# A change to a kernel

A Trainium2 kernel in Tile. Each change is traced through the code before it is run; then its result is given, and at the end why.

## The inputs

From the reference program:

~~~python
D_MODEL = 2048
BATCH = 1
SEQ = 256
DEPTH = 1
DEC_BATCH = 8
DEC_SEQ = 1
PAST_LEN = 2048
PAGE_SIZE = 128
POOL_WINDOWS = (2, 4, 8, 16)
N_POOL_GROUPS = len(POOL_WINDOWS)
POOL_GROUP_DIM = D_MODEL // 8
POOL_DIM = N_POOL_GROUPS * POOL_GROUP_DIM
POOL_BUF = max(POOL_WINDOWS) - 1
GDN_HEAD_DIM = 128
GDN_HEADS = D_MODEL // GDN_HEAD_DIM
GDN_DIM = GDN_HEADS * GDN_HEAD_DIM
QKV_DIM = 3 * GDN_DIM
CONV_WIDTH = 4
CONV_BUF = CONV_WIDTH - 1
CHUNK = 64
D_FF = -(-8 * D_MODEL // (3 * 256)) * 256
PLE_DIM = 256
EPS = 1e-6
POOL_OFF = 0
QKV_OFF = POOL_OFF + POOL_DIM
Z_OFF = QKV_OFF + QKV_DIM
A_OFF = Z_OFF + GDN_DIM
B_OFF = A_OFF + GDN_HEADS
GP_OFF = B_OFF + GDN_HEADS
GG_OFF = GP_OFF + D_MODEL
IN_COLS = GG_OFF + D_MODEL
kernel_name = "pool_gdn_gated_hybrid_step"
_drawn_inputs = setup_inputs
def setup_inputs(seed: int = 0) -> dict:
    key = jax.random.key(seed)
    ks = jax.random.split(key, 24)
    nrm = lambda k, s, sc: jax.random.normal(k, s, jnp.float32) * sc
    L = DEPTH
    u = jax.random.uniform(ks[10], (L, GDN_HEADS), jnp.float32)
    dt = jnp.exp(u * (math.log(0.1) - math.log(1e-3)) + math.log(1e-3))
    return {
        "x_prompt": nrm(ks[0], (BATCH, SEQ, D_MODEL), 1.0),
        "x_sample": nrm(ks[1], (DEC_BATCH, DEC_SEQ, D_MODEL), 1.0),
        "p_prompt": nrm(ks[2], (L, BATCH, SEQ, PLE_DIM), 1.0),
        "p_sample": nrm(ks[3], (L, DEC_BATCH, DEC_SEQ, PLE_DIM), 1.0),
        "state_pool": nrm(ks[4], (L, DEC_BATCH, POOL_BUF, POOL_DIM), 1.0),
        "state_conv": nrm(ks[5], (L, DEC_BATCH, CONV_BUF, QKV_DIM), 1.0),
        "state_ssm": nrm(ks[6], (L, DEC_BATCH, GDN_HEADS, GDN_HEAD_DIM, GDN_HEAD_DIM), 0.1),
        "norm_mix": 1.0 + nrm(ks[7], (L, D_MODEL), 0.02),
        "w_in": nrm(ks[8], (L, D_MODEL, IN_COLS), D_MODEL ** -0.5),
        "pool_w": nrm(ks[9], (L, N_POOL_GROUPS, POOL_GROUP_DIM, POOL_GROUP_DIM), POOL_GROUP_DIM ** -0.5),
        "pool_scale": 1.0 + nrm(ks[11], (L, POOL_DIM), 0.02),
        "conv_w": nrm(ks[12], (L, CONV_WIDTH, QKV_DIM), CONV_WIDTH ** -0.5),
        "a_log": jnp.log(jax.random.uniform(ks[13], (L, GDN_HEADS), jnp.float32, 1.0, 16.0)),
        "dt_bias": dt + jnp.log(-jnp.expm1(-dt)),
        "gdn_norm": 1.0 + nrm(ks[14], (L, GDN_HEAD_DIM), 0.02),
        "w_pool_up": nrm(ks[15], (L, POOL_DIM, D_MODEL), POOL_DIM ** -0.5),
        "w_gdn_up": nrm(ks[16], (L, GDN_DIM, D_MODEL), GDN_DIM ** -0.5),
        "w_o": nrm(ks[17], (L, D_MODEL, D_MODEL), D_MODEL ** -0.5),
        "norm_ffn": 1.0 + nrm(ks[18], (L, D_MODEL), 0.02),
        "w_gate_up": nrm(ks[19], (L, D_MODEL, 2 * D_FF), D_MODEL ** -0.5),
        "w_down": nrm(ks[20], (L, D_FF, D_MODEL), D_FF ** -0.5),
        "w_ple": nrm(ks[21], (L, PLE_DIM, D_MODEL), PLE_DIM ** -0.5),
        "w_ple_gate": nrm(ks[22], (L, D_MODEL, D_MODEL), D_MODEL ** -0.5),
        "norm_final": 1.0 + nrm(ks[23], (D_MODEL,), 0.02),
    }
def setup_inputs(seed=0):
    import zlib
    import numpy as np
    out = dict(_drawn_inputs(seed))
    spreads = {}
    factors = {'pool_scale': 6.626, 'gdn_norm': 8.0, 'norm_ffn': 4.567, 'norm_final': 2.884}
    for name, (base, spread) in spreads.items():
        noise = np.random.default_rng([zlib.crc32(name.encode()), seed]).standard_normal(out[name].shape)
        drawn = base * np.exp(spread * noise) if base else spread * noise
        out[name] = __import__('jax').numpy.asarray(drawn.astype(out[name].dtype))
    for name, factor in factors.items():
        out[name] = (out[name] * factor).astype(out[name].dtype)
    return out
~~~

## The kernel

This version passes the check below. Parts that the changes do not touch are left out, as marked.

~~~python
from contextlib import ExitStack
import concourse.bass as bass
import concourse.tile as tile
from concourse import mybir
from concourse.masks import make_identity
from concourse._compat import with_exitstack
F32 = mybir.dt.float32
F32R = mybir.dt.float32r
AF = mybir.ActivationFunctionType
ALU = mybir.AluOpType
AX = mybir.AxisListType
P = 128
W1, W2, W3 = 6, 3, 7
WA, WB, WC, WD = 4, 5, 6, 2
TP = 256
NS = 8
NT = TP + NS
D = 2048
KT = D // P
H = 16
HD = 128
DFF = 5632
EPS = 1e-6
WIN = (2, 4, 8, 16)
KB = 2
NL = 4
J0 = 1
XC = ((0,256),(256,512),(512,1024),(1024,1536),(1536,2048))
NP = 1
PA = ('DVE', 'Activation', 'Pool')
PINS = [PA, PA, (), (), (), (), (), ()]
GH = 4
def bc(ap, shape):
    return ap.broadcast_to(shape)
class Step:
    def __init__(self, ctx, tc, ins, outs):
        self.ctx, self.tc, self.nc = ctx, tc, tc.nc
        self.i, self.o = ins, outs
        nc = self.nc
        ps = bass.MemoryType.PSUM
        self.cp = ctx.enter_context(tc.tile_pool(name="cp", bufs=1))
        self.big = ctx.enter_context(tc.tile_pool(name="big", bufs=6))
        self.wp = ctx.enter_context(tc.tile_pool(name="wp", bufs=4))
        self.ev = ctx.enter_context(tc.tile_pool(name="ev", bufs=4))
        self.accp = ctx.enter_context(tc.tile_pool(name="accp", bufs=5, space=ps))
        self.psp = ctx.enter_context(tc.tile_pool(name="psp", bufs=3, space=ps))
        self.dp = ctx.enter_context(tc.tile_pool(name="dp", bufs=2, space=bass.MemoryType.DRAM))
# ... lines 48 to 61 left out
    def pin(self, n0):
        ins = self.nc.cur_bb.bb.instructions
        for k in range(n0, len(ins)):
            e = ins[k].engine
            if str(e).split(".")[-1] in self.pins:
                for j in range(k - 1, -1, -1):
                    if ins[j].engine == e:
                        self.tc.add_manual_dep(ins[k], ins[j].name, mybir.DependencyInfo(
                            mybir.DependencyClass.NoSync, mybir.DependencyReason.DATA), reason="order")
                        break
    def step(self, gen):
        n0 = len(self.nc.cur_bb.bb.instructions)
        c = next(gen, None)
        self.pin(n0)
        if c is None:
            return True, 0
        if c > 0:
            self.budget -= c
            return False, 0
        return False, int(-c)
    def tick(self):
        self.budget = min(self.budget + self.rate, 2 * self.rate)
        for lane in list(self.lanes):
            lane[1] -= 1
            if lane[1] > 0:
                continue
            done, lane[1] = self.step(lane[0])
            if done:
                self.lanes.remove(lane)
        if self.post and self.budget > 0:
            cost, fn = self.post.pop(0)
            n0 = len(self.nc.cur_bb.bb.instructions)
            fn()
            self.pin(n0)
            self.budget -= cost
        if self.wait > 0:
            self.wait -= 1
        while self.main and self.budget > 0 and not self.wait:
            done, self.wait = self.step(self.main[0])
            if done:
                self.main.pop(0)
    def lane(self, gen):
        self.lanes.append([gen, 0])
    def drain(self):
        while self.post or self.lanes or self.main:
            self.budget = 1e9
            if self.post:
                self.post.pop(0)[1]()
            for lane in list(self.lanes):
                if self.step(lane[0])[0]:
                    self.lanes.remove(lane)
            if self.main and self.step(self.main[0])[0]:
                self.main.pop(0)
        self.budget, self.wait = 0.0, 0
    def e4(self, name, dt=F32):
        return self.ev.tile([P, 4 * NT], dt, tag="e4", name=self.nm(name))
    def e1(self, name, w=NT):
        return self.ev.tile([P, 16 + NT], F32, tag="e1", name=self.nm(name), bufs=8)[:, :w]
    def nm(self, s):
        self.n += 1
        return f"{s}_{self.n}"
    def B(self, name, dt=F32):
        return self.big.tile([P, KT * NT], dt, tag="B", name=self.nm(name))
    def B3(self, name, dt=F32):
        return self.B(name, dt).rearrange("p (k t) -> p k t", t=NT)
    def L3(self, name):
        return self.late.tile([P, KT, NT], F32R, tag="L", name=self.nm(name), bufs=1)
    def ps(self, name):
        return self.psp.tile([P, 512], F32, tag="ps", name=self.nm(name))
    def add(self, out, a, b, eng=None):
        (eng or self.nc.vector).tensor_tensor(out=out, in0=a, in1=b, op=ALU.add)
    def sub(self, out, a, b, eng=None):
        (eng or self.nc.vector).tensor_tensor(out=out, in0=a, in1=b, op=ALU.subtract)
    def mul(self, out, a, b, eng=None):
        (eng or self.nc.vector).tensor_tensor(out=out, in0=a, in1=b, op=ALU.mult)
    def stt(self, out, a, s, b, op0=ALU.mult, op1=ALU.add):
        self.nc.vector.scalar_tensor_tensor(out=out, in0=a, scalar=s, in1=b, op0=op0, op1=op1)
    def ts(self, out, a, s1, s2=None, op0=ALU.mult, op1=None, eng=None):
        kw = {} if op1 is None else {"op1": op1}
        (eng or self.nc.vector).tensor_scalar(out=out, in0=a, scalar1=s1, scalar2=s2, op0=op0, **kw)
    def act(self, out, a, f, **kw):
        self.nc.scalar.activation(out, a, f, **kw)
    def copy(self, out, a):
        self.nc.scalar.activation(out, a, AF.Copy)
    def scl(self, out, a, s):
        self.nc.scalar.activation(out, a, AF.Identity, scale=s)
    def dma(self, out, in_):
        self.tc.keep_in_program_order(self.nc.sync.dma_start(out, in_))
    def mm(self, out, lhsT, rhs, start=True, stop=True, pin=True):
        ins = self.nc.tensor.matmul(out, lhsT, rhs, start=start, stop=stop)
        if pin:
            self.tc.keep_in_program_order(ins)
    def tr(self, out, in_):
        k = in_.shape[0]
        self.tc.keep_in_program_order(self.nc.tensor.transpose(out=out, in_=in_, identity=self.ident[:k, :k]))
    def split(self, hi, lo, src):
        self.copy(hi, src)
        self.sub(lo, src, hi.bitcast(F32))
    def powr(self, out, in_, e):
        n = in_.shape[1]
        t = self.mhalf if e < 0 else self.phalf
        self.nc.gpsimd.tensor_tensor(out=out, in0=in_, in1=t[: in_.shape[0], :n], op=ALU.pow)
    def stream(self):
        i = self.i
        w_in = i["w_in"][0]
        def cols(src, r0, K, c0, n=512):
            for k in range(0, K, KB):
                yield src, r0 + k, min(KB, K - k), c0, n
        wi = lambda c0: cols(w_in, 0, KT, c0)
        for hg in range(4):
            for part in (1, 0, 2, 3):
                yield from wi(1024 + part * D + hg * 512)
        yield from wi(9248)
        yield from wi(9248 + 512)
        yield from wi(0)
        yield from wi(512)
        yield from wi(9248 + 1024)
        yield from cols(i["pool_w"][0].rearrange("g k n -> (g k) n"), 0, 8, 0, 256)
        for mg in range(4):
            if mg == 3:
                yield from wi(9248 + 1536)
            yield from cols(i["w_pool_up"][0], 0, 8, 512 * mg)
        for mg in range(4):
            yield from wi(11296 + 512 * mg)
            yield from cols(i["w_gdn_up"][0], 0, KT, 512 * mg)
        for mg in range(4):
            yield from cols(i["w_o"][0], 0, KT, 512 * mg)
        for g0, ng in ((0, 4), (4, 4), (8, 3)):
            for g in range(g0, g0 + ng):
                for c0 in (512 * g, DFF + 512 * g):
                    yield from cols(i["w_gate_up"][0], 0, KT, c0)
            for mg in range(4):
                yield from cols(i["w_down"][0], 4 * g0, 4 * ng, 512 * mg)
        for mg in range(4):
            yield from cols(i["w_ple_gate"][0], 0, KT, 512 * mg)
            yield from cols(i["w_ple"][0], 0, 2, 512 * mg)
    def wload(self):
        a = next(self.strm, None)
        if a is None:
            return
        src, k0, nk, c0, n = a
        raw = self.wp.tile([P, KB, 512], F32, tag="wr", name=self.nm("wr"), bufs=3)[:, :nk, :n]
        self.nc.sync.dma_start(raw, src[k0 * P:(k0 + nk) * P, c0:c0 + n].rearrange("(k p) c -> p k c", p=P))
        self.raws.append((raw, nk, n))
    def first(self, n):
        return self.tc.high_priority(offset=n) if n else ExitStack()
    def wsplit(self):
        n0 = len(self.nc.cur_bb.bb.instructions)
        with self.first(self.PW):
            self.wsplit_()
        if self.nsp <= NP:
            self.pin(n0)
        self.LA = min(self.LA + (self.nsp > NL), self.LM)
    def wsplit_(self):
        raw, nk, n = self.raws.pop(0)
        hi = self.wp.tile([P, KB, 512], F32R, tag="wh", name=self.nm("wh"))[:, :nk, :n]
        lo = self.wp.tile([P, KB, 512], F32R, tag="wl", name=self.nm("wl"))[:, :nk, :n]
        self.nsp += 1
        if self.pool_every and self.nsp % self.pool_every == 0:
            self.copy(hi, raw)
            self.sub(lo, raw, hi.bitcast(F32), self.nc.gpsimd)
        else:
            self.split(hi, lo, raw)
        self.pre.append((hi, lo))
    def wblock(self):
        while len(self.pre) < self.LA:
# ... lines 228 to 232 left out
        while len(self.raws) < self.LD:
            n = len(self.raws)
            self.wload()
            if len(self.raws) == n:
                break
        return self.pre.pop(0)
    def gemm(self, K, xh, xl, evac):
        accs = [self.accp.tile([P, 512], F32, tag="acc", name=self.nm("acc"))[:, :NT] for _ in range(4)]
        for k0 in range(0, K, KB):
            nk = min(KB, K - k0)
            wh, wl = self.wblock()
            for m in range(4):
                for kk in range(nk):
                    k = k0 + kk
                    h = wh[:, kk, m * P:(m + 1) * P]
                    l = wl[:, kk, m * P:(m + 1) * P]
                    self.mm(accs[m], h, xh[:, k], start=(k == 0), stop=False, pin=False)
                    self.mm(accs[m], h, xl[:, k], start=False, stop=False, pin=False)
                    self.mm(accs[m], l, xh[:, k], start=False, stop=(k == K - 1), pin=False)
                if k0 + nk == K:
                    with self.first(self.PE_):
                        evac(m, accs[m])
                self.tick()
    def consts(self):
        nc, cp, i = self.nc, self.cp, self.i
        c = lambda shape, name, dt=F32: cp.tile(shape, dt, name=name)
        self.ident = c([P, P], "ident")
        make_identity(nc, self.ident)
        self.ones = c([P, P], "ones")
        nc.vector.memset(self.ones, 1.0)
        self.mhalf = c([P, 64], "mhalf")
        nc.vector.memset(self.mhalf, -0.5)
        self.copy(c([P, 1], "warm"), self.ones[:, 0:1])
    def consts2(self):
        nc, cp, i = self.nc, self.cp, self.i
        c = lambda shape, name, dt=F32: cp.tile(shape, dt, name=name)
# ... lines 269 to 291 left out
    def params_load(self):
        nc, i = self.nc, self.i
        self.nrow = self.cp.tile([16, P], F32, name="nrow")
        self.dma(self.nrow, i["norm_mix"][0].rearrange("(k p) -> k p", p=P))
    def params(self):
        pp = self.ps("prm")
        self.tr(pp[:, :16], self.nrow)
        self.nm_col = self.cp.tile([P, 16], F32, name="nmcol")
        self.nc.vector.tensor_copy(self.nm_col, pp[:, :16])
        self.g_mix = lambda k: self.nm_col[:, k:k + 1]
    def params2(self):
        nc, i = self.nc, self.i
        rows = self.e4("prow")[:41, :P]
        for r, (nm, n) in zip((0, 16, 32, 40), (("norm_ffn", 16), ("norm_final", 16),
                                                ("pool_scale", 8), ("gdn_norm", 1))):
            src = i[nm] if len(i[nm].shape) == 1 else i[nm][0]
            self.dma(rows[r:r + n, :], src.rearrange("(k p) -> k p", p=P))
        yield -8
        pp = self.ps("prm")
        self.tr(pp[:, :41], rows)
        yield -1
        pc = self.cp.tile([P, 41], F32, name="pcol")
        nc.vector.tensor_copy(pc, pp[:, :41])
        self.g_ffn = lambda k: pc[:, k:k + 1]
        self.g_fin = lambda k: pc[:, 16 + k:17 + k]
        self.p_sc = lambda k: pc[:, 32 + k:33 + k]
        self.g_gdn = pc[:, 40:41]
    def conv_load(self):
        nc, i = self.nc, self.i
        self.crow = self.e4("crow")[:96, :2 * P].rearrange("r (j p) -> r j p", j=2)
        for j in range(2):
            self.dma(self.crow[:, j, :], i["conv_w"][0, 2 * j:2 * j + 2].rearrange("i (t p) -> (i t) p", p=P))
    def conv_state(self):
        nc, cp, i, o = self.nc, self.cp, self.i, self.o
# ... lines 326 to 328 left out
        for j in range(2):
            self.tr(cpz[:, j * 96:(j + 1) * 96], self.crow[:, j, :])
        load = lambda r: self.dma(rows[r], st[:, r, :].rearrange("b (t p) -> t b p", p=P))
        rows = [self.e4("crows")[:48, :1024].rearrange("t (b p) -> t b p", b=NS)]
        load(0)
        yield -1
        self.cw = cp.tile([P, 4, 48], F32, name="cw")
        nc.vector.tensor_copy(self.cw.rearrange("p i t -> p (i t)"), cpz[:, :192])
        self.spre = cp.tile([P, 48, NS], F32, name="spre")
        yield -4
        for r in range(3):
            if r < 2:
                rows.append(self.e4("crows")[:48, :1024].rearrange("t (b p) -> t b p", b=NS))
                load(r + 1)
            p = self.ps("cst")[:, :384].rearrange("p (b t) -> p b t", b=NS)
# ... lines 344 to 350 left out
            else:
                tmp = self.e4("cstt")[:, :384].rearrange("p (t b) -> p t b", b=NS)
                self.mul(tmp, pv, w)
                self.add(self.spre, self.spre, tmp)
            if r < 2:
                yield -3
        self.dma(o["conv_s"][0, :, 0:2, :], i["state_conv"][0, :, 1:3, :])
    def load_x(self, between=None):
        nc, i = self.nc, self.i
        x = self.B("x")[:, :2 * D].rearrange("p (b d) -> p b d", b=2)
        xs = [self.e4("xs")[:NS, :1024] for _ in range(2)]
        for n, (c0, c1) in enumerate(XC):
            self.dma(x[:, :, c0:c1], i["x_prompt"][0, :, c0:c1].rearrange("(b p) d -> p b d", p=P))
            if c0 in (0, 1024):
                self.dma(xs[c0 // 1024], i["x_sample"][:, 0, c0:c0 + 1024])
            if between:
                between(n)
        return x, xs
    def xpose(self, x, xs, k):
        t = self.ps("xt")[:, :NT]
        for b in range(2):
            self.tr(t[:, b * P:(b + 1) * P], x[:, b, k * P:(k + 1) * P])
        c = (k % 8) * P
        self.tr(t[:, TP:NT], xs[k // 8][:, c:c + P])
        return t
    def input_norm(self, x, xs):
        nc = self.nc
        ssq = self.cp.tile([P, 3, 4], F32, name="ssq")
        nc.vector.memset(ssq, 0.0)
        self.hh = self.B3("hh", F32R)
        self.hl = self.B3("hl", F32R)
        sqj = self.e4("sqj")
        def tile_(k):
            t = self.xpose(x, xs, k)
            self.scl(self.hh[:, k], t, self.g_mix(k))
            self.stt(self.hl[:, k], t, self.g_mix(k), self.hh[:, k].bitcast(F32), ALU.mult, ALU.subtract)
        def squares(c):
            cs = slice(c * 512, c * 512 + 512)
            self.act(sqj[:, :512], x[:, 0, cs], AF.Square, accum_out=ssq[:, 0, c:c + 1])
            xc = (c % 2) * 512
            self.act(sqj[:NS, :512], xs[c // 2][:, xc:xc + 512], AF.Square, accum_out=ssq[:NS, 2, c:c + 1])
            nc.vector.scalar_tensor_tensor(out=sqj[:, 512:1024], in0=x[:, 1, cs], scalar=1.0, in1=x[:, 1, cs],
                                           op0=ALU.mult, op1=ALU.mult, accum_out=ssq[:, 1, c:c + 1])
        for k in range(2 * J0):
            tile_(k)
        yield -1
        for j in range(J0, 8):
            tile_(2 * j)
            yield -1
            tile_(2 * j + 1)
            yield -1
            if J0 <= j < J0 + 4:
                squares(j - J0)
            if j == 5:
                r = self.cp.tile([P, 3], F32, name="rin")
                nc.vector.tensor_reduce(r, ssq, axis=AX.X, op=ALU.add)
                self.ts(r, r, 1.0 / D, EPS, ALU.mult, ALU.add)
                self.powr(r, r, -0.5)
            if j == 6:
                p = self.spread_rows(r)
            yield -1
            if j == 6:
                self.rx = self.cp.tile([P, NT], F32, name="rx")
                self.copy(self.rx, p)
            yield -1
    def spread_rows(self, r):
        p = self.ps("rb")[:, :NT]
        for b in range(3):
            n = P if b < 2 else NS
            self.mm(p[:, b * P:b * P + n], r[:n, b:b + 1].broadcast_to([n, P]), self.ident[:n, :n])
        return p
    def decays(self):
        nc, cp, i = self.nc, self.cp, self.i
        pool = self.gw
        wv = lambda t: t[:, :KT * 32].rearrange("p (k c) -> p k c", k=KT)
        wab = wv(self.e4("wab"))
        self.dma(wab, i["w_in"][0, :, 9216:9248].rearrange("(k p) c -> p k c", p=P))
        alog = pool.tile([P, H], F32, name="alog", bufs=1)
        dtb = pool.tile([P, H], F32, name="dtb", bufs=1)
        self.dma(alog, i["a_log"][0:1, :].broadcast_to([P, H]))
        self.dma(dtb, i["dt_bias"][0:1, :].broadcast_to([P, H]))
        yield -5
        wabh, wabl = wv(self.e4("wabh", F32R)), wv(self.e4("wabl", F32R))
        self.split(wabh, wabl, wab)
        yield -2
        pa = self.ps("ab")[:32, :NT]
        for k in range(KT):
            self.mm(pa, wabh[:, k], self.hh[:, k], start=(k == 0), stop=False)
            self.mm(pa, wabh[:, k], self.hl[:, k], start=False, stop=False)
            self.mm(pa, wabl[:, k], self.hh[:, k], start=False, stop=(k == KT - 1))
            if k % 4 == 3:
                yield 0.3
        abf = self.e1("abf")[:32]
        self.mul(abf, pa, self.rx[:32])
        ab = pool.tile([P, 3, 32], F32, name="ab", bufs=1)
# ... lines 446 to 455 left out
        t = lambda n: pool.tile([P, 3, H], F32, name=n, bufs=1)
        self.beta = cp.tile([P, 3, H], F32, name="beta")
# ... lines 458 to 466 left out
        yield -2
        self.ts(s, e, 2.0, None, ALU.add)
        nc.vector.reciprocal(s, s)
        self.mul(s, s, e)
        self.mul(s2, s, s)
        self.ts(eb, eb, 1.0, None, ALU.add)
        nc.vector.reciprocal(self.beta, eb)
        self.ts(pl, s2, 1.0 / 17, 1.0 / 15, ALU.mult, ALU.add)
        yield 0.6
        for d in (13, 11, 9, 7, 5, 3, 1):
            self.mul(pl, pl, s2)
            self.ts(pl, pl, 1.0 / d, None, ALU.add)
            if d in (9, 3):
                yield 0.6
# ... lines 481 to 486 left out
        g2 = g[:, 0:2, :].rearrange("p b h -> p (b h)")
        for a, m in enumerate((self.tri, self.mst, self.ones)):
            self.mm(gp[:, a, :], m, g2)
        egs = pool.tile([NS, H], F32, name="egs", bufs=1)
        self.act(egs, g[:NS, 2, :], AF.Exp)
        yield -1
        ngc = pool.tile([P, 32], F32, name="ngc", bufs=1)
        self.ts(ngc, gp[:, 0], -1.0)
        g3 = pool.tile([P, 3, 32], F32, name="g3", bufs=1)
        rest = pool.tile([P, 32], F32, name="grest", bufs=1)
# ... lines 497 to 500 left out
        self.eg = cp.tile([P, 3, 2, H], F32, name="eg")
        self.act(self.eg.rearrange("p a b h -> p a (b h)"), gp, AF.Exp)
        self.negc = cp.tile([P, H], F32, name="negc")
        dg = self.e4("dgm")[:NS, :2 * H * NS].rearrange("p (a h b) -> p a h b", a=2, h=H)
        idb = self.ident[:NS, :NS].unsqueeze(1).broadcast_to([NS, H, NS])
        self.mul(dg[:, 0], idb, egs.unsqueeze(2).broadcast_to([NS, H, NS]))
        yield -1
        gt = self.ps("gt")[:96, :P]
        self.tr(gt, g3.rearrange("p a c -> p (a c)"))
        self.ts(self.negc, self.eg[:, 0, 1, :], -1.0)
        yield -1
        gcT = pool.tile([96, P], F32, name="gcT", bufs=1)
        self.copy(gcT, gt)
        self.mul(dg[:, 1], idb, self.beta[:NS, 2, :].unsqueeze(2).broadcast_to([NS, H, NS]))
        self.dm = self.B("dm")[:, :H * TP].rearrange("p (h b c) -> p h b c", h=H, b=2)
        def mask(q):
            rm = self.e4("gm", F32R)[:96, :512].rearrange("p (j t) -> p j t", j=4)
            c = (q % 2) * H + (q // 2) * 4
            self.mul(rm, gcT.unsqueeze(1).broadcast_to([96, 4, P]),
                     self.dmask[:, c:c + 4].unsqueeze(2).broadcast_to([96, 4, P]), nc.gpsimd)
            return rm
# ... lines 522 to 527 left out
        self.sc = cp.tile([P, 2, H, NS], F32, name="scb")
# ... lines 529 to 542 left out
    def qkv(self, part, hg, dst):
        nc, o = self.nc, self.o
        c0 = part * D + hg * 512
        tl = self.ev.tile([P, 44], F32, tag="tl", name=self.nm("tl"), bufs=2)
        tlv = lambda a, n: tl[:, a:a + 4 * n].rearrange("p (t m) -> p m t", m=4)
        def evac(m, ps):
            j = part * KT + hg * 4 + m
            y = dst[:, m]
            w = lambda r: self.cw[:, r, j:j + 1]
            u = self.e1("u")
            self.mul(u, ps, self.rx)
            tap = lambda r: self.stt(y[:, 3 - r:TP], u[:, 0:TP - 3 + r], w(r), y[:, 3 - r:TP])
            def a():
                nc.gpsimd.tensor_copy(tlv(0, 3)[:, m], u[:, 253:TP])
                nc.gpsimd.tensor_copy(tlv(12, 8)[:, m], u[:, TP:NT])
                self.scl(y, u, w(3))
            def b():
                tap(2)
                self.add(y[:, TP:NT], y[:, TP:NT], self.spre[:, j, :], nc.gpsimd)
            def c():
                tap(1)
                tap(0)
            def d():
                self.act(y, y, AF.Silu)
                if m == 3:
                    self.ready.add((part, hg))
            self.post += [(0.1, a), (0.4, b), (0.8, c), (0.1, d)]
        self.gemm(KT, self.hh, self.hl, evac)
        def tail():
            while self.post:
                yield -1
            yield -2
            tp = self.ps("tlp")[:44, :P]
            self.tr(tp, tl)
            yield -1
            ts = self.ev.tile([44, P], F32, tag="tls", name=self.nm("tls"), bufs=2)
            self.copy(ts, tp)
            yield -3
            rows = lambda ap: ap.rearrange("t (m c) -> t m c", m=4)
            self.dma(rows(o["conv_p"][0, 0, :, c0:c0 + 512]), ts[0:12, :])
            self.dma(rows(o["conv_s"][0, :, 2, c0:c0 + 512]), ts[12:44, :])
        self.lane(tail())
    def gdn(self, hg, q, k, v):
# ... lines 586 to 596 left out
        V = cut(t2, 0, 2).rearrange("p (h b c) -> p h b c", h=GH, b=2)
        u = cut(t2, 2, 2).rearrange("p (h b c) -> p h b c", h=GH, b=2)
        X = cut(t2, 4, 1).rearrange("p (a c) -> p a c", c=64)
# ... lines 600 to 604 left out
        small = lambda n, sh: gw.tile(sh, F32, tag=n, name=self.nm(n), bufs=2)
        so = small("so", [P, 2, 2, GH])
        junk = gw.tile([P, P], F32, tag="junk", name=self.nm("junk"), bufs=1)
        def four_t(src, g):
            pt = self.ps("kv").rearrange("p (h b c) -> p h b c", h=2, b=2)
            for hh in range(2):
                for b in range(2):
                    self.tr(pt[:, hh, b], src[:, 2 * g + hh, col(b)])
            return pt
# ... lines 614 to 638 left out
        def prods(h):
            pp = self.ps("pp").rearrange("p (b a c) -> p b a c", b=2, a=2)
            for b in range(2):
                self.mm(pp[:, b, 0], k[:, h, col(b)], k[:, h, col(b)])
                self.mm(pp[:, b, 1], k[:, h, col(b)], q[:, h, col(b)])
            return pp
# ... lines 645 to 655 left out
        A = dm.rearrange("p h b c -> p (h b) c")
# ... lines 657 to 670 left out
        scr = self.dp.tile([4, G8, 32, 32], F32, tag="scr", name=self.nm("scr"))
# ... lines 672 to 695 left out
        scr2 = self.dp.tile([8, 4, 4, G8, 32], F32, tag="scr2", name=self.nm("scr2"))
# ... lines 697 to 707 left out
        for e in (0, 2):
            E, O = sl(e, 32), sl(e + 1, 32)
# ... lines 710 to 712 left out
        for e in (0, 2):
            O = sl(e + 1, 32)
            nc.vector.tensor_copy(X[O, :, 0:32], px[O, :, 0:32])
        yield -2
        py = self.ps("py").rearrange("p (a c) -> p a c", c=64)
        for e in (0, 2):
            E, O = sl(e, 32), sl(e + 1, 32)
# ... lines 720 to 724 left out
        for e in (0, 2):
            E, O = sl(e, 32), sl(e + 1, 32)
# ... lines 727 to 737 left out
        py = self.ps("py").rearrange("p (a c) -> p a c", c=64)
# ... lines 739 to 816 left out
    def bcol(self, out, col):
        self.mm(out, col.broadcast_to([P, P]), self.ident)
    def gdn_sample(self, pool):
        nc, o = self.nc, self.o
        n32 = GH * NS
        HN = H * NS
        fl = lambda t: t.rearrange("p h b -> p (h b)")
        big = lambda n: pool.tile([P, HN], F32, name=n)
        small = lambda n, sh: pool.tile(sh, F32, tag=n, name=self.nm(n), bufs=2)
        kf, qf, vf = (fl(self.qkv_s[:, a]) for a in range(3))
        g8 = lambda t: t.rearrange("p (s j) -> p s j", j=4)
        kq = pool.tile([P, 4, 144], F32, name="kq")
        nc.gpsimd.memset(kq, 0.0)
        def spread(hg):
            for a, t in enumerate((kf, qf)):
                nc.gpsimd.tensor_copy(kq[:, :, 8 * a:8 * a + 120:17].rearrange("p j s -> p s j"),
                                      g8(t[:, hg * n32:(hg + 1) * n32]))
# ... lines 834 to 845 left out
        s3 = pool.tile([P, 3], F32, name="s3")
# ... lines 847 to 849 left out
        S = {}
        def load(hg, h):
            S[hg, h] = pool.tile([P, NS, HD], F32, tag="S", name=self.nm("S"), bufs=4)
            self.dma(S[hg, h], self.i["state_ssm"][0, :, hg * GH + h].rearrange("b d e -> d b e"))
        order = list(range(GH - 1, -1, -1))
        def swap(hg, h):
            yield -2
            self.dma(o["ssm_s"][0, :, hg * GH + h].rearrange("b d e -> d b e"), S.pop((hg, h)))
            if hg < 3:
                yield -3
                load(hg + 1, h)
# ... lines 861 to 889 left out
        ks = pool.tile([96, 4, P], F32R, name="ks")
        self.copy(ks, ksp[:96])
        kqp = [None]
        def kqmm(hg, h):
            while (hg, h) not in S:
                yield -1
            if h == order[0]:
                kqp[0] = self.ps("kqp")
            for sl in (2 * h + 1, 2 * h):
                wd = 32 if sl == 7 else 16
                for j in range(4):
                    nc.tensor.matmul(kqp[0][32 * j:32 * j + wd, :P], kq[:, j, 16 * sl:16 * sl + wd],
                                     S[hg, h][:, 4 * (sl % 2) + j, :], start=(sl == 7), stop=(sl == 0),
                                     tile_position=(0, 32 * j))
# ... lines 904 to 907 left out
        for hg in range(4):
            cs = slice(hg * n32, (hg + 1) * n32)
            kqs = pool.tile([P, P], F32, tag="kqs", name=self.nm("kqs"), bufs=1)
# ... lines 911 to 930 left out
            vs = pool.tile([96, P], F32, tag="vs", name=self.nm("vs"), bufs=1)
# ... lines 932 to 937 left out
            def mask(h, c):
                self.mul(rm[:, 4 * c:4 * c + 4], vs.unsqueeze(1).broadcast_to([96, 4, HD]),
                         self.dmask[:, h * NS + 4 * c:h * NS + 4 * c + 4].unsqueeze(2).broadcast_to([96, 4, HD]),
                         nc.gpsimd)
# ... lines 942 to 979 left out
    def zgate(self, g):
        def evac(m, ps):
            h = 4 * g + m
            self.mul(self.go[:, h], ps, self.rx)
            self.act(self.go[:, h], self.go[:, h], AF.Silu)
        self.gemm(KT, self.hh, self.hl, evac)
    def split_o(self):
        for j in range(KT):
            self.split(self.gh[:, j], self.gl[:, j], self.go[:, j])
            yield 0.35
    def pool_state(self):
        nc, i, o = self.nc, self.i, self.o
        rows = self.e4("sprow")[:120, :1024]
        self.dma(rows, i["state_pool"][0].rearrange("b r c -> (b r) c"))
        self.dma(o["pool_s"][0, :, 0:14, :], i["state_pool"][0, :, 1:15, :])
        yield -8
        pre = self.cp.tile([P, 8, NS], F32, name="ppre")
# ... lines 997 to 1007 left out
    def mixer(self):
# ... lines 1009 to 1016 left out
        for a in range(2):
            tl = self.ev.tile([P, 92], F32, tag="ptl", name=self.nm("ptl"), bufs=1)
            def evac(m, ps, tl=tl, a=a):
                j = 4 * a + m
                w = WIN[j // 2]
                up = self.e1("up", 16 + NT)
                nc.gpsimd.memset(up[:, 0:16], 0.0)
                self.mul(up[:, 16:], ps, self.rx)
                box = {}
                def p0():
                    tlv = lambda a0, n: tl[:, a0:a0 + 4 * n].rearrange("p (t m) -> p m t", m=4)
                    nc.gpsimd.tensor_copy(tlv(0, 15)[:, m], up[:, 16 + 241:16 + TP])
                    nc.gpsimd.tensor_copy(tlv(60, 8)[:, m], up[:, 16 + TP:])
                    src, sh = up, 1
                    while sh < w:
                        dst = self.e1("sw", 16 + TP)
                        lo = 2 * sh - 1
                        self.add(dst[:, lo:], src[:, lo:16 + TP], src[:, lo - sh:16 + TP - sh])
                        src, sh = dst, 2 * sh
                    box["s"] = src[:, 16:16 + TP]
                def p1():
                    s, u = box["s"], up[:, 16:]
                    d = box["d"] = self.e1("dd")
                    self.stt(d[:, w - 1:TP], s[:, w - 1:], 1.0 / w, u[:, w - 1:TP], ALU.mult, ALU.subtract)
                    self.mul(d[:, 0:w - 1], s[:, 0:w - 1], self.inv[:, 0:w - 1])
                    self.sub(d[:, 0:w - 1], d[:, 0:w - 1], u[:, 0:w - 1])
                    self.add(d[:, TP:], pre[:, j], u[:, TP:NT])
                    self.stt(d[:, TP:], d[:, TP:], 1.0 / w, u[:, TP:NT], ALU.mult, ALU.subtract)
                def p2():
                    self.split(dh[:, j], dl[:, j], box["d"])
                n = {2: 1, 4: 2, 8: 3, 16: 4}[w]
                self.post += [(0.35 * n, p0), (0.75, p1), (0.35, p2)]
            self.gemm(KT, self.hh, self.hl, evac)
            def tail(tl=tl, a=a):
                while self.post:
# ... lines 1052 to 1056 left out
                ts = self.ev.tile([92, P], F32, tag="pts", name=self.nm("pts"), bufs=1)
                self.copy(ts, tp)
                yield -3
                cs = slice(512 * a, 512 * a + 512)
                rows = lambda ap: ap.rearrange("t (m c) -> t m c", m=4)
                self.dma(rows(o["pool_p"][0, 0, :, cs]), ts[0:60, :])
                self.dma(rows(o["pool_s"][0, :, 14, cs]), ts[60:92, :])
            self.lane(tail())
        def mix():
            for g in range(4):
                whp, wl = self.wblock()
                for m in range(2):
                    acc = self.accp.tile([P, 512], F32, tag="acc", name=self.nm("pacc"))[:, :NT]
                    for k in range(2):
                        j = 2 * g + k
                        hs = whp[:, k, m * P:(m + 1) * P]
                        ls = wl[:, k, m * P:(m + 1) * P]
                        self.mm(acc, hs, dh[:, j], start=(k == 0), stop=False)
                        self.mm(acc, hs, dl[:, j], start=False, stop=False)
                        self.mm(acc, ls, dh[:, j], start=False, stop=(k == 1))
                    jo = 2 * g + m
                    self.scl(self.ph[:, jo], acc, self.p_sc(jo))
                    self.stt(self.pl[:, jo], acc, self.p_sc(jo), self.ph[:, jo].bitcast(F32), ALU.mult, ALU.subtract)
                    self.tick()
        return mix
    def gate(self):
        sg = self.e4("sg").rearrange("p (m t) -> p m t", m=4)
        def evac(m, ps):
            self.mul(sg[:, m], ps, self.rx)
            self.act(sg[:, m], sg[:, m], AF.Sigmoid)
        self.gemm(KT, self.hh, self.hl, evac)
        return sg
    def merge_pool(self, mg):
        sg = self.pend[mg] if mg < 3 else self.gate()
        def evac(m, ps):
            self.mul(self.m1[:, 4 * mg + m], ps, sg[:, m])
        self.gemm(8, self.ph, self.pl, evac)
    def merge_gdn(self, mg):
        sg = self.gate()
        if mg == 3:
            self.main += [self.p_rows(), self.resid()]
        def evac(m, ps):
            j = 4 * mg + m
            mj = self.m1[:, j]
            self.mul(sg[:, m], ps, sg[:, m])
            def a():
                self.add(mj, mj, sg[:, m])
                self.split(self.mh[:, j], self.ml[:, j], mj)
            self.post.append((0.7, a))
        self.gemm(KT, self.gh, self.gl, evac)
    def resid(self):
        x, xs = self.load_x()
        self.x = self.B3("resid")
        yield -16
        for k in range(KT):
            t = self.xpose(x, xs, k)
            yield -1
            self.copy(self.x[:, k], t)
    def out_proj(self):
        nc = self.nc
        self.xh = self.B3("xnh", F32R)
        self.xl = self.B3("xnl", F32R)
        self.ss = self.late.tile([P, NT], F32, tag="ss", name=self.nm("ss"), bufs=1)
        for mg in range(4):
            def evac(m, ps):
                j = 4 * mg + m
                xj = self.x[:, j]
                self.add(xj, ps, xj)
                def a():
                    self.scl(self.xh[:, j], xj, self.g_ffn(j))
                    self.stt(self.xl[:, j], xj, self.g_ffn(j), self.xh[:, j].bitcast(F32), ALU.mult, ALU.subtract)
                    self.sumsq(j, xj, nc.gpsimd)
                self.post.append((0.4, a))
            self.gemm(KT, self.mh, self.ml, evac)
    def sumsq(self, j, xj, eng):
        if j == 0:
            self.act(self.ss, xj, AF.Square)
        else:
            t = self.e1("sst")
            self.act(t, xj, AF.Square)
            self.add(self.ss, self.ss, t, eng)
    def rcol(self):
        nc = self.nc
        p = self.ps("rc")[:, :3]
        r = self.late.tile([P, 3], F32, tag="rcol", name=self.nm("rcol"), bufs=1)
# ... lines 1142 to 1145 left out
        yield -1
        self.ts(r[:, 0:2], p[:, 0:2], 1.0 / D, EPS, ALU.mult, ALU.add)
        self.ts(r[:NS, 2:3], p[:NS, 2:3], 1.0 / D, EPS, ALU.mult, ALU.add)
        self.powr(r, r, -0.5)
        self.r = r
    def rbcast(self):
        yield -5
        yield from self.rcol()
        yield -3
        p = self.spread_rows(self.r)
        yield -1
        self.rb = self.late.tile([P, NT], F32, tag="rb", name=self.nm("rb"), bufs=1)
        self.copy(self.rb, p)
    def ffn(self):
        nc = self.nc
        self.lane(self.rbcast())
        for g0, ng in ((0, 4), (4, 4), (8, 3)):
            hh = self.B3("hidh", F32R)
            hl = self.L3("hidl") if g0 == 4 else self.B3("hidl", F32R)
            for g in range(g0, g0 + ng):
                gs = self.e4("gs").rearrange("p (m t) -> p m t", m=4)
                def evg(m, ps, gs=gs):
                    self.mul(gs[:, m], ps, self.rb)
                    def a():
                        self.act(gs[:, m], gs[:, m], AF.Silu)
                        self.mul(gs[:, m], gs[:, m], self.rb, nc.gpsimd)
                    self.post.append((0.1, a))
                def evu(m, ps, gs=gs, g=g, hh=hh, hl=hl):
                    j = 4 * (g - g0) + m
                    t = gs[:, m]
                    self.mul(t, ps, t)
                    self.post.append((0.35, lambda: self.split(hh[:, j], hl[:, j], t)))
                self.gemm(KT, self.xh, self.xl, evg)
                self.gemm(KT, self.xh, self.xl, evu)
            last = g0 + ng == 11
            if last:
                self.yh = self.B3("x2h", F32R)
                self.yl = self.B3("x2l", F32R)
            for mg in range(4):
                def evd(m, ps):
                    j = 4 * mg + m
                    self.add(self.x[:, j], ps, self.x[:, j])
                    if last:
                        self.post.append((0.35, lambda: self.split(self.yh[:, j], self.yl[:, j], self.x[:, j])))
                self.gemm(4 * ng, hh, hl, evd)
    def p_rows(self):
        nc, i = self.nc, self.i
        pr = self.e4("prompt_p")[:, :512].rearrange("p (b d) -> p b d", b=2)
        self.dma(pr, i["p_prompt"][0, 0].rearrange("(b p) d -> p b d", p=P))
        psm = self.e1("sample_p", 256)[:NS]
        self.dma(psm, i["p_sample"][0, :, 0, :])
        yield -6
        self.pth = self.late.tile([P, 2, NT], F32R, name="pth")
        self.ptl = self.late.tile([P, 2, NT], F32R, name="ptl2")
        for k in range(2):
            t = self.ps("pt")[:, :NT]
            for b in range(2):
                self.tr(t[:, b * P:(b + 1) * P], pr[:, b, k * P:(k + 1) * P])
            self.tr(t[:, TP:NT], psm[:, k * P:(k + 1) * P])
            yield -1
            self.split(self.pth[:, k], self.ptl[:, k], t)
    def ple(self):
        nc, o = self.nc, self.o
        y = self.B("ytok")[:, :2 * D].rearrange("p (b d) -> p b d", b=2)
        ys = [self.e4("ys")[:NS, :1024] for _ in range(2)]
        self.ss = self.late.tile([P, NT], F32, tag="ss", name=self.nm("ss"), bufs=1)
        def out(j, g):
# ... lines 1213 to 1229 left out
            else:
                self.copy(yj, pv)
            self.copy(ys[j // 8][:, (j % 8) * P:(j % 8 + 1) * P], pt[:NS, TP:TP + P])
        last = []
        for mg in range(4):
            sg = self.e4("sgp").rearrange("p (m t) -> p m t", m=4)
            def evg(m, ps):
                self.act(sg[:, m], ps, AF.Sigmoid)
            def evp(m, ps):
                self.mul(sg[:, m], ps, sg[:, m])
                if mg == 3:
                    xj = self.x[:, 12 + m]
                    self.add(xj, xj, sg[:, m])
                    if m < 2:
                        self.sumsq(12 + m, xj, nc.gpsimd)
                    else:
                        last.append(self.e1("sst"))
                        if m == 3:
                            self.mul(last[-1], xj, xj)
                        else:
                            self.act(last[-1], xj, AF.Square)
                self.main.append(out(4 * mg + m, sg[:, m]))
            self.gemm(KT, self.yh, self.yl, evg)
            self.gemm(2, self.pth, self.ptl, evp)
        r = self.late.tile([P, 3], F32, tag="rcol", name=self.nm("rcol"), bufs=1)
        nc.vector.memset(r, 1.0)
        nb = (P, P, NS)
        rc = [self.accp.tile([P, 512], F32, tag="acc", name=self.nm("acc")) for _ in range(3)]
        for t in [self.ss] + last:
            for b in range(3):
                self.mm(rc[b][:nb[b], 0:1], t[:, b * P:b * P + nb[b]], self.ones[:, 0:1],
                        start=(t is self.ss), stop=(t is last[-1]))
        for b in range(3):
            self.ts(r[:nb[b], b:b + 1], rc[b][:nb[b], 0:1], 1.0 / D, EPS, ALU.mult, ALU.add)
        self.powr(r, r, -0.5)
        self.drain()
        for c in range(4):
            cs = slice(c * 512, (c + 1) * 512)
            for b in range(2):
                if b:
                    self.scl(y[:, b, cs], y[:, b, cs], r[:, b:b + 1])
                else:
                    self.ts(y[:, b, cs], y[:, b, cs], r[:, b:b + 1])
                self.dma(o["y_p"][0, b * P:(b + 1) * P, cs], y[:, b, cs])
        for c in range(2):
            self.ts(ys[c], ys[c], r[:NS, 2:3])
            self.dma(o["y_s"][:, 0, c * 1024:(c + 1) * 1024], ys[c])
    def run(self):
        tc = self.tc
        self.params_load()
        x, xs = self.load_x(lambda c: self.wload() if c < 3 else None)
        self.conv_load()
        self.consts()
        self.params()
        self.consts2()
        start = self.input_norm(x, xs)
        next(start)
        self.lane(start)
        self.lane(self.conv_state())
        self.go = self.B3("go")
        self.qkv_s = self.cp.tile([P, 3, H, NS], F32, name="qkv_s")
        with tc.tile_pool(name="gw", bufs=2) as gw:
            self.gw = gw
            for hg in range(4):
                q = gw.tile([P, 4, NT], F32, tag="q", name=self.nm("q"), bufs=2)
                k = gw.tile([P, 4, NT], F32, tag="k", name=self.nm("k"), bufs=2)
                v = gw.tile([P, 4, NT], F32, tag="v", name=self.nm("v"), bufs=1)
                self.qkv(1, hg, k)
                if hg == 0:
                    self.lane(self.decays())
                    self.main += [self.params2(), self.pool_state()]
                self.pins = PINS[1 + hg]
                self.qkv(0, hg, q)
                self.qkv(2, hg, v)
                self.main.append(self.gdn(hg, q, k, v))
                self.zgate(hg)
            self.pend = [self.gate(), self.gate()]
            self.drain()
        with tc.tile_pool(name="sm", bufs=1) as sm:
            self.main.append(self.gdn_sample(sm))
            self.pins = PINS[5]
            mix = self.mixer()
            self.pend.append(self.gate())
            mix()
            self.m1 = self.B3("m1")
            for mg in range(4):
                self.merge_pool(mg)
            self.drain()
        self.late = self.ctx.enter_context(tc.tile_pool(name="late", bufs=1))
        self.gh = self.B3("gh", F32R)
        self.gl = self.B3("gl", F32R)
        self.pins = PINS[6]
        self.main.append(self.split_o())
        self.mh = self.B3("mh", F32R)
        self.ml = self.L3("ml")
        for mg in range(4):
            self.merge_gdn(mg)
        self.drain()
        self.rate = 1.0
        self.pins = PINS[7]
        self.out_proj()
        self.ffn()
        self.ple()
_INS = ['x_prompt', 'x_sample', 'p_prompt', 'p_sample', 'state_pool', 'state_conv', 'state_ssm',
        'norm_mix', 'w_in', 'pool_w', 'pool_scale', 'conv_w', 'a_log', 'dt_bias', 'gdn_norm',
        'w_pool_up', 'w_gdn_up', 'w_o', 'norm_ffn', 'w_gate_up', 'w_down', 'w_ple', 'w_ple_gate',
        'norm_final']
_OUTS = [('y_p', (1, 256, 2048)), ('y_s', (8, 1, 2048)),
         ('pool_p', (1, 1, 15, 1024)), ('conv_p', (1, 1, 3, 6144)), ('ssm_p', (1, 1, 16, 128, 128)),
         ('pool_s', (1, 8, 15, 1024)), ('conv_s', (1, 8, 3, 6144)), ('ssm_s', (1, 8, 16, 128, 128))]
@with_exitstack
def kernel_body(ctx: ExitStack, tc: tile.TileContext, ins, outs):
    Step(ctx, tc, ins, outs).run()
def kernel(**inputs):
    import numpy as _np
    import concourse.bacc as _bacc
    import concourse.tile as _tile
    from concourse import mybir as _mybir
    from concourse.bass_utils import run_bass_kernel_spmd as _run
    nc = _bacc.Bacc("TRN2", target_bir_lowering=False, num_devices=1)
    arrays, ins, outs = {}, {}, {}
    for name in _INS:
        a = _np.ascontiguousarray(inputs[name])
        arrays[f"in_{name}_dram"] = a
        ins[name] = nc.dram_tensor(f"in_{name}_dram", a.shape, _mybir.dt.from_np(a.dtype), kind="ExternalInput").ap()
    for i, (name, shape) in enumerate(_OUTS):
        outs[name] = nc.dram_tensor(f"out_{i}_dram", shape, F32, kind="ExternalOutput").ap()
    with _tile.TileContext(nc) as tc:
        kernel_body(tc, ins, outs)
    r = _run(nc, [arrays], core_ids=[0])
    return tuple(r.results[0][f"out_{i}_dram"] for i in range(len(_OUTS)))
~~~

## The check

Each version is built for the chip and then run in the instruction-level simulator with its race detector on. The run must end, and the outputs must be finite and agree with the reference within bounds. A version can fail by a data race, a semaphore race, a deadlock, NaN or inf, wrong values, a read of memory that it has not written, or a refusal by the build. The simulator fills memory that was never written with NaN and refuses most reads of bytes that still belong to an earlier tile. Tile gives a tile its slot at its first write; tiles of one tag take their slots in the order in which the code first writes them, while other ready work may be reordered; a deadlock over slots is found when the kernel is built.

## Change 1, to the kernel above

~~~diff
--- before.py
+++ after.py
@@ -23,7 +23,8 @@
 EPS = 1e-6
 WIN = (2, 4, 8, 16)
 KB = 2
-NL = 4
+JS = 2
+NL = 5
 J0 = 1
 XC = ((0,256),(256,512),(512,1024),(1024,1536),(1536,2048))
 NP = 1
@@ -173,16 +174,18 @@
                 yield from wi(1024 + part * D + hg * 512)
         yield from wi(9248)
         yield from wi(9248 + 512)
+        yield from wi(9248 + 1024)
         yield from wi(0)
         yield from wi(512)
-        yield from wi(9248 + 1024)
+        yield from wi(11296)
         yield from cols(i["pool_w"][0].rearrange("g k n -> (g k) n"), 0, 8, 0, 256)
         for mg in range(4):
             if mg == 3:
                 yield from wi(9248 + 1536)
             yield from cols(i["w_pool_up"][0], 0, 8, 512 * mg)
+        for mg in range(1, 4):
+            yield from wi(11296 + 512 * mg)
         for mg in range(4):
-            yield from wi(11296 + 512 * mg)
             yield from cols(i["w_gdn_up"][0], 0, KT, 512 * mg)
         for mg in range(4):
             yield from cols(i["w_o"][0], 0, KT, 512 * mg)
@@ -380,10 +383,17 @@
         self.hh = self.B3("hh", F32R)
         self.hl = self.B3("hl", F32R)
         sqj = self.e4("sqj")
+        xt = self.B3("xT")
+        self.xd = self.dp.tile([4, P, 4, NT], F32, tag="xd", name="xd", bufs=1)
+        def keep(k, t):
+            self.copy(xt[:, k], t)
+            if k % 4 == 3:
+                self.dma(self.xd[k // 4], xt[:, k - 3:k + 1])
         def tile_(k):
             t = self.xpose(x, xs, k)
             self.scl(self.hh[:, k], t, self.g_mix(k))
             self.stt(self.hl[:, k], t, self.g_mix(k), self.hh[:, k].bitcast(F32), ALU.mult, ALU.subtract)
+            return t
         def squares(c):
             cs = slice(c * 512, c * 512 + 512)
             self.act(sqj[:, :512], x[:, 0, cs], AF.Square, accum_out=ssq[:, 0, c:c + 1])
@@ -391,14 +401,15 @@
             self.act(sqj[:NS, :512], xs[c // 2][:, xc:xc + 512], AF.Square, accum_out=ssq[:NS, 2, c:c + 1])
             nc.vector.scalar_tensor_tensor(out=sqj[:, 512:1024], in0=x[:, 1, cs], scalar=1.0, in1=x[:, 1, cs],
                                            op0=ALU.mult, op1=ALU.mult, accum_out=ssq[:, 1, c:c + 1])
-        for k in range(2 * J0):
-            tile_(k)
-        yield -1
+        ts = [tile_(k) for k in range(2 * J0)]
+        yield -1
+        for k, t in enumerate(ts):
+            keep(k, t)
         for j in range(J0, 8):
-            tile_(2 * j)
-            yield -1
-            tile_(2 * j + 1)
-            yield -1
+            for k in (2 * j, 2 * j + 1):
+                t = tile_(k)
+                yield -1
+                keep(k, t)
             if J0 <= j < J0 + 4:
                 squares(j - J0)
             if j == 5:
@@ -408,11 +419,13 @@
                 self.powr(r, r, -0.5)
             if j == 6:
                 p = self.spread_rows(r)
-            yield -1
+            if j > JS:
+                yield -1
             if j == 6:
                 self.rx = self.cp.tile([P, NT], F32, name="rx")
                 self.copy(self.rx, p)
-            yield -1
+            if j > JS:
+                yield -1
     def spread_rows(self, r):
         p = self.ps("rb")[:, :NT]
         for b in range(3):
@@ -1079,8 +1092,9 @@
                     self.stt(self.pl[:, jo], acc, self.p_sc(jo), self.ph[:, jo].bitcast(F32), ALU.mult, ALU.subtract)
                     self.tick()
         return mix
-    def gate(self):
-        sg = self.e4("sg").rearrange("p (m t) -> p m t", m=4)
+    def gate(self, sg=None):
+        if sg is None:
+            sg = self.e4("sg").rearrange("p (m t) -> p m t", m=4)
         def evac(m, ps):
             self.mul(sg[:, m], ps, self.rx)
             self.act(sg[:, m], sg[:, m], AF.Sigmoid)
@@ -1092,26 +1106,23 @@
             self.mul(self.m1[:, 4 * mg + m], ps, sg[:, m])
         self.gemm(8, self.ph, self.pl, evac)
     def merge_gdn(self, mg):
-        sg = self.gate()
         if mg == 3:
             self.main += [self.p_rows(), self.resid()]
         def evac(m, ps):
             j = 4 * mg + m
             mj = self.m1[:, j]
-            self.mul(sg[:, m], ps, sg[:, m])
+            sg = self.gg[:, j]
+            self.mul(sg, ps, sg)
             def a():
-                self.add(mj, mj, sg[:, m])
+                self.add(mj, mj, sg)
                 self.split(self.mh[:, j], self.ml[:, j], mj)
             self.post.append((0.7, a))
         self.gemm(KT, self.gh, self.gl, evac)
     def resid(self):
-        x, xs = self.load_x()
         self.x = self.B3("resid")
-        yield -16
-        for k in range(KT):
-            t = self.xpose(x, xs, k)
-            yield -1
-            self.copy(self.x[:, k], t)
+        for a in range(4):
+            self.dma(self.x[:, 4 * a:4 * a + 4], self.xd[a])
+            yield -4
     def out_proj(self):
         nc = self.nc
         self.xh = self.B3("xnh", F32R)
@@ -1303,25 +1314,30 @@
                 self.qkv(2, hg, v)
                 self.main.append(self.gdn(hg, q, k, v))
                 self.zgate(hg)
-            self.pend = [self.gate(), self.gate()]
+            self.pend = [self.gate() for _ in range(3)]
             self.drain()
         with tc.tile_pool(name="sm", bufs=1) as sm:
             self.main.append(self.gdn_sample(sm))
             self.pins = PINS[5]
             mix = self.mixer()
-            self.pend.append(self.gate())
+            self.gg = self.B3("gg")
+            gg = lambda mg: self.gate(self.gg[:, 4 * mg:4 * mg + 4])
+            gg(0)
             mix()
             self.m1 = self.B3("m1")
             for mg in range(4):
                 self.merge_pool(mg)
+            for mg in range(1, 3):
+                gg(mg)
             self.drain()
         self.late = self.ctx.enter_context(tc.tile_pool(name="late", bufs=1))
         self.gh = self.B3("gh", F32R)
-        self.gl = self.B3("gl", F32R)
+        self.gl = self.L3("gl")
         self.pins = PINS[6]
         self.main.append(self.split_o())
+        gg(3)
         self.mh = self.B3("mh", F32R)
-        self.ml = self.L3("ml")
+        self.ml = self.B3("ml", F32R)
         for mg in range(4):
             self.merge_gdn(mg)
         self.drain()
~~~

### Trace

1. The diff in order.
- `JS = 2` is new; `NL` goes from 4 to 5.
- `stream`: gate columns 9248+1024 move before `wi(0)`, `wi(11296)` goes before `pool_w`, and the other three 11296 blocks go before all `w_gdn_up`.
- `input_norm`: a new B tile `xT`, a DRAM tile `xd` [4,128,4,264] (tag xd, bufs 1), and `keep`, which copies PSUM `t` after a yield and stores every fourth k. Two yields become conditional on `j > JS`.
- `gate` takes an optional destination. `merge_gdn` reads `self.gg[:, j]`.
- `resid` loads `xd` by four DMAs, without transposes.
- `run`: three pending gates, B tile `gg`, `gl` in tag L, `ml` in tag B.

2. `NL` and `JS`. `self.LA = min(self.LA + (self.nsp > NL), self.LM)` starts growing one split later and keeps its cap `LM`. `JS` is a module global defined before use. Part of `wblock` is left out; a slower rise of the look-ahead asks for no more slots.

3. Does the stream still match consumption?
- Calls after the heads: three `gate()` take 9248, 9760, 10272. `mixer` takes 0 and 512. `gg(0)` takes 11296. `mix` takes four `pool_w` blocks.
- `merge_pool` takes w_pool_up 0, 1, 2; for mg 3 `self.gate()` first takes 9248+1536, then w_pool_up 3.
- `gg(1)`, `gg(2)`, `gg(3)` take 11808, 12320, 12832; four `w_gdn_up` and four `w_o` follow.
- The generator yields exactly this order, so every block meets its own weights.

4. Is `hh[:, k]` written in code before the first `gemm` reads it? Block b reads k = 2b, 2b+1 after 4b ticks.
- `next(start)` writes k = 0, 1. The lane starts with counter 0, so tick 1 does keep 0, 1 and tile 2; tick 2 keep 2, tile 3; tick 3 keep 3, squares(0), tile 4; tick 4 tile 5. Block 1 needs 2, 3 after tick 4: present.
- j = 3 gives tiles 6, 7 at ticks 5, 6. Its yields then apply: tiles 8, 9 at 9, 10; 10, 11 at 13, 14; 12, 13 at 17, 18; 14, 15 at 21, 22. Block 7 needs the last pair after tick 28.
- `squares` runs for j = 1..4, by tick 11; the reduction is at j = 5, tick 15. `self.rx` is written at tick 20, and the first `evac` comes after tick 28.

The shorter schedule only makes the tiles earlier.

5. Does holding `t` across a yield exhaust the three "ps" slots? Before `keep(k)` at the next tick, the lane has one live `t`; `conv_state` adds `cpz` or one `p` in between. At the start two tiles are held, but no other printed ps allocation lies between `next(start)` and tick 1, where the start lane runs first and keeps both. `spread_rows` comes after `keep(13)`, so `p` replaces a `t`. Each `keep` precedes, in code order, the allocation of the lane's next tile. No wait runs backwards.

6. Operands of `keep`. The ScalarE copy reads fp32 PSUM and writes fp32 SBUF, which is legal; the DMA goes SBUF to DRAM, so the Trainium skill's rule that DMA cannot reach PSUM is respected. `xt[:, k-3:k+1]` is [128,4,264], equal to `xd[k // 4]`; k = 3, 7, 11, 15 fill all four blocks. `resid` reads blocks 0..3 into `self.x[:, 4a:4a+4]`, covering k = 0..15 including the 8 sample columns. The Trainium skill says two DMAs on one engine or queue are not ordered for a read after a write, only the completion semaphore is; `xd` is a tile of pool `dp`, as `scr` is, so the write-to-read edge is tracked and a wait is emitted.

7. B slots, six in all.
- Start: x, hh, hl, xT, go, dm are six. xT frees after its fourth store, x after tile 15 and squares. Further B use in `gdn` is left out; by then two slots come free, as many as the earlier version had once x was gone.
- Mixer: hh, hl, go plus what the left-out lines 1009 to 1016 take. `dh`, `dl`, `ph`, `pl` have eight k-tiles each, so two B tiles could hold them; then `gg` is the sixth. `m1` is first written in `merge_pool(0)`, after `mix()` has read the last of `dh`, `dl`, so it takes that slot. The allocation itself is not printed.
- Late: hh, hl, go, gg, m1, with gh taking the slot of `ph`/`pl`. After `gg(3)` and `split_o`, hh, hl and go free three slots for mh, ml, resid, in that first-write order.
- `out_proj`: xh, xl take slots from gg, m1, gh. `ffn` then has x, xh, xl and three others, as before.

8. Tag L has one slot. `gl` is last read in `merge_gdn(3)`; the next L tile is `hidl` at `g0 == 4`, written well after. The pool `late` is entered before `L3("gl")`, and `ml` moving to B leaves one L tile at a time.

9. Is `gh` written before `merge_gdn(0)` reads it? `split_o` is put in `main`, then `gg(3)` gives 32 ticks, the same number that the gate inside the old `merge_gdn(0)` gave, before the same reads. 16 steps at 0.35 with the same rate and an empty `post` after `drain` finish as they did.

10. e4 has four slots, and three are now held by `pend` from before the `gw` drain. One remains for `gdn(3)`, `gdn_sample` and the mixer. The earlier version also reached three pending gates, before `mix()`, with `gdn_sample` possibly still running. The printed `gdn` and mixer lines allocate no e4; left-out lines could. At `merge_pool(3)` the new gate takes whichever e4 slot is free; `pend[0]`, `pend[1]` and `pend[2]` are already read. A cycle would need two simultaneous e4 tiles in unseen lines.

11. `merge_gdn` closures: `j`, `mj`, `sg` are locals of each `evac`, so the posted `a` keeps its own slices. `self.mul(sg, ps, sg)` has one PSUM input, as VectorE requires. All 16 columns of `gg` are written: 0..3 by `gg(0)`, 4..11 inside `sm`, 12..15 by `gg(3)`.

12. Is `self.x` ready for `out_proj`? `resid` is queued at mg 3 after `p_rows`, and `drain` finishes the generators before `out_proj` reads it. The removed `load_x` takes its own tiles and DMAs along, and the transposes and copies in `resid` go with it.

13. Weighing: no fault appears in the printed lines. The riskiest new access is the read of `xd` in `resid`, closed by the tracked tile and by the four stores at k = 3, 7, 11, 15. Remaining doubt is a slot deadlock through unseen B or e4 tiles. The forecast is a pass.

Verdict before the run: it passes the check (chance of passing: 82 in 100).

### Result

The version passed the check.

## Why change 1 passed

A near version read memory that it had not written, or went out of bounds:

~~~text
RuntimeError: Attempt to read data for sbuf tensor gh_1271_10336 (id: 992) accessed memory that's potentially conflicting with
  - pob_852_7267 (line 125, id: 668)
~~~

From that version to this one:

~~~diff
--- before.py
+++ after.py
@@ -1328,14 +1328,15 @@
             for mg in range(4):
                 self.merge_pool(mg)
-            for mg in range(1, 4):
+            for mg in range(1, 3):
                 gg(mg)
             self.drain()
         self.late = self.ctx.enter_context(tc.tile_pool(name="late", bufs=1))
         self.gh = self.B3("gh", F32R)
-        self.gl = self.B3("gl", F32R)
+        self.gl = self.L3("gl")
         self.pins = PINS[6]
         self.main.append(self.split_o())
+        gg(3)
         self.mh = self.B3("mh", F32R)
-        self.ml = self.L3("ml")
+        self.ml = self.B3("ml", F32R)
         for mg in range(4):
             self.merge_gdn(mg)
~~~

The place most likely to break was `gh` at the start of `merge_gdn(0)`. `gemm` emits the matmuls of each `m` of a block before the `self.tick()` that follows them, and until the next `self.drain()`, which comes after all four `merge_gdn` calls, `split_o` runs only from ticks. In the original kernel `sg = self.gate()` opened `merge_gdn` and gave 8 blocks × 4 = 32 ticks between queuing `split_o` and the first `self.gemm(KT, self.gh, self.gl, evac)`. Change 1 removes that call. `gg(3)`, placed after `self.main.append(self.split_o())`, gives the 32 ticks back, enough for 16 steps of cost 0.35 (the rate itself is set in left-out lines, but the old distance was the same).

The near version ran all three later gates before the drain, so `split_o` was queued and `merge_gdn(0)` followed with no tick. Its first matmul reads `gh[:, 0]` before any write; the message names `gh_1271` against `pob_852`, likely an earlier tile of tag B whose bytes the slot still held. The deciding rule, that most reads of bytes still belonging to an earlier tile are refused, comes from the check, and the message shows it for this read.

Moving `gl` to tag L fits the new order: during `gg(3)`, hh, hl, go, gg, m1 and gh already fill six B slots. A B-tag `gl` there was not run.

On a chip. No chip run of this version is shown, and a pass in the simulator leaves that open.

The trace in hindsight. The forecast was right. Step 9 decided it: it asked whether `gh` is written before `merge_gdn(0)` reads it and counted 32 ticks from `gg(3)`, equal to the removed gate; the near run failed at exactly that read. Step 13 named the `xd` read as riskiest instead, though step 9 had closed the sharper risk. The tick table of step 4 and the stream order of step 3 recount correctly. Steps 2, 7 and 10 rested partly on left-out lines, and step 9 on a rate set out of sight. The pass settles the open slot doubts of steps 7 and 10 for this build: no deadlock over B or e4.

To carry over. When a change moves or removes a gemm whose ticks drive a queued generator, count the ticks left between queuing that generator and the first read of the tiles it writes. Then recount the tag's live tiles over that stretch.
